# A change to a kernel

A Trainium2 kernel in raw Bass. Each change is traced through the code before it is run; then its result is given, and at the end why.

## The inputs

From the reference program:

~~~python
D_MODEL = 1024
BATCH = 1
SEQ = 1024
DEPTH = 1
N_META = 16
NORM_EPS = 1e-6
RWKV_HEADS = 16
RWKV_HEAD_DIM = 64
RWKV_WIDTH = RWKV_HEADS * RWKV_HEAD_DIM
DECAY_LORA = 64
AAA_LORA = 64
GATE_LORA = 128
RWKV_GN_EPS = 64e-5
RWKV_COLS = 3 * RWKV_WIDTH + DECAY_LORA + AAA_LORA + GATE_LORA
DIFF_HEADS = 8
DIFF_HEAD_DIM = 64
DIFF_V_DIM = 2 * DIFF_HEAD_DIM
DIFF_QK_WIDTH = DIFF_HEADS * 2 * DIFF_HEAD_DIM
DIFF_V_WIDTH = DIFF_HEADS * DIFF_V_DIM
DIFF_COLS = 2 * DIFF_QK_WIDTH + DIFF_V_WIDTH
ROPE_THETA = 500000.0
ROPE_DIM = DIFF_HEAD_DIM // 4
Q_BLOCK = 128
GATE_COLS = 2 * D_MODEL
IN_COLS = RWKV_COLS + DIFF_COLS + GATE_COLS
N_GROUPS = 4
EXPERTS_PER_GROUP = 8
N_EXPERTS = N_GROUPS * EXPERTS_PER_GROUP
TOP_K = 2
EXPERT_FF = 512
MOE_BLOCK = 128
kernel_name = 'hybrid_rwkv7_diffattn_hmoe'
~~~

The reference program's inputs, by name, type and shape:

~~~text
x: float32 [1, 1024, 1024]
meta_tokens: float32 [16, 1024]
norm1_w: float32 [1, 1024]
w_in: float32 [1, 1024, 8448]
rwkv_mu: float32 [1, 3328]
rwkv_w0: float32 [1, 1024]
rwkv_w2: float32 [1, 64, 1024]
rwkv_a0: float32 [1, 1024]
rwkv_a2: float32 [1, 64, 1024]
rwkv_g2: float32 [1, 128, 1024]
rwkv_k_k: float32 [1, 1024]
rwkv_k_a: float32 [1, 1024]
rwkv_r_k: float32 [1, 16, 64]
rwkv_ln_w: float32 [1, 1024]
rwkv_ln_b: float32 [1, 1024]
q_norm_w: float32 [1, 64]
k_norm_w: float32 [1, 64]
lambda_q1: float32 [1, 64]
lambda_k1: float32 [1, 64]
lambda_q2: float32 [1, 64]
lambda_k2: float32 [1, 64]
diff_subln_w: float32 [1, 128]
w_branch_rwkv: float32 [1, 1024, 1024]
w_branch_diff: float32 [1, 1024, 1024]
w_out: float32 [1, 1024, 1024]
norm2_w: float32 [1, 1024]
router_group_w: float32 [1, 1024, 4]
router_group_b: float32 [1, 4]
router_expert_w: float32 [1, 1024, 32]
router_expert_b: float32 [1, 32]
expert_w_gate: float32 [1, 32, 1024, 512]
expert_w_up: float32 [1, 32, 1024, 512]
expert_w_down: float32 [1, 32, 512, 1024]
~~~

## The kernel

This version passes the check below. Parts that the changes do not touch are left out, as marked.

~~~python
import math
from contextlib import ExitStack
import numpy as np
import concourse.bass as bass
from concourse import mybir
F32 = mybir.dt.float32
F32R = mybir.dt.float32r
I32 = mybir.dt.int32
BF16 = mybir.dt.bfloat16
U32 = mybir.dt.uint32
ALU = mybir.AluOpType
ACT = mybir.ActivationFunctionType
AX = mybir.AxisListType
META, SEQ, D = 16, 1024, 1024
T = META + SEQ
TT = 104
NT = T // TT
TC = 52
# ... lines 19 to 21 left out
RH, RD = 16, 64
# ... lines 23 to 26 left out
DH, DD = 8, 64
# ... lines 28 to 30 left out
OPEN = 16
# ... lines 32 to 38 left out
    for _ in range(n):
        nc.tensor.matmul(out, c.ident[:], c.ident[:], start=True, stop=True)
class Chain:
    def __init__(self, eng, sem, start=0):
        self.eng, self.sem, self.n = eng, sem, start
# ... lines 44 to 47 left out
def scope(nc, st):
    def sb(name, shape, dt=F32):
        return st.enter_context(nc.sbuf_tensor(name, shape, dt))
    def ps(name, shape):
        return st.enter_context(nc.psum_tensor(name, shape, F32))
    sems = []
    def sem(name, first=OPEN):
        sems.append((nc.alloc_semaphore(name), first))
        return sems[-1][0]
    def begin():
        nc.all_engine_barrier()
        opening = [(x, first) for x, first in sems if first]
        for n, (x, first) in enumerate(opening):
            (nc.gpsimd, nc.tensor, nc.vector, nc.scalar)[n % 4].sem_inc(x, first)
        return st.enter_context(nc.Block())
    st.callback(lambda: nc.clear_and_free_semaphores([x for x, _ in sems]))
    return sb, ps, sem, begin
def constants(nc, c):
    with ExitStack() as st:
        sb, ps, sem, begin = scope(nc, st)
        zeroed = sem("ident_zeroed")
        block = begin()
        @block.gpsimd
        def _(pool):
            nc.gpsimd.memset(c.eps[:], EPS).then_inc(zeroed, 1)
            nc.gpsimd.memset(c.ident[:], 0.0).then_inc(zeroed, 1)
            pool.wait_ge(zeroed, 2 + OPEN)
            nc.gpsimd.affine_select(out=c.ident[:], in_=c.ident[:], compare_op=ALU.not_equal, fill=1.0,
                                    base=0, pattern=[[-1, 128]], channel_multiplier=1).then_inc(zeroed, 1)
            pool.wait_ge(zeroed, 3 + OPEN)
def norm1(nc, c):
    with ExitStack() as st:
        sb, ps, sem, begin = scope(nc, st)
# ... lines 81 to 90 left out
        u_done, t_done, high, low = sem("n1_u_done"), sem("n1_t_done"), sem("n1_high"), sem("n1_low")
        padded, early_in = sem("n1_padded"), sem("n1_early_in")
        block = begin()
        here = lambda t: slice(t * TT, (t + 1) * TT)
        @block.gpsimd
        def _(pool):
            for x in (c.uH, c.uL):
                nc.gpsimd.memset(x[:, :, T:TP].bitcast(F32), 0.0).then_inc(padded, 1)
            pool.wait_ge(padded, 2 + OPEN)
# ... lines 100 to 102 left out
        def _(sp):
            sp.dma_start(h[0:META, 0, :], c.meta_tokens).then_inc(h_in[0], 16)
            sp.dma_start(h[META:TT, 0, :], c.x[0, 0:TT - META, :]).then_inc(h_in[0], 16)
            sp.dma_start(w[:], c.norm1_w.to_broadcast([TT, D])).then_inc(w_in, 16)
            for t in range(1, NT):
                sp.dma_start(h[:, t, :], c.x[0, t * TT - META:(t + 1) * TT - META, :]).then_inc(h_in[t], 16)
            w_v = c.w_in.rearrange("o (p k) f -> p (o k) f", k=KD)
            for j in range(2):
                lora = 3 * D + 128 * j
                sp.dma_start(c.fw[:, j], w_v[:, :, lora:lora + 128]).then_inc(early_in, 16)
            sp.wait_ge(early_in, 32 + OPEN)
        @block.scalar
        def _(act):
            def spread(t):
                act.wait_ge(h_in[t], (32 if t == 0 else 16) + OPEN)
                nc.scalar.activation(sq[:], h[:, t, :], ACT.Square, accum_out=ms[:, t:t + 1]).then_inc(sq_done, 1)
                act.wait_ge(sq_done, t + 1 + OPEN)
                nc.scalar.activation(rs[:, t:t + 1], ms[:, t:t + 1], ACT.Sqrt, bias=c.eps[0:TT, :], scale=1.0 / D).then_inc(rs_done, 1)
            spread(0)
            spread(1)
            for t in range(NT):
                if t + 2 < NT:
                    spread(t + 2)
                act.wait_ge(t_done, t + 1 + OPEN)
                nc.scalar.copy(wide(c.uH, t), turned(t)).then_inc(high, 1)
        @block.vector
        def _(dve):
# ... lines 130 to 138 left out
            for t in range(NT):
# ... lines 140 to 142 left out
                nc.vector.tensor_tensor(wide(c.uL, t), turned(t), wide(c.uH, t), ALU.subtract).then_inc(low, 1)
            dve.wait_ge(low, NT + OPEN)
        @block.tensor
        def _(pe):
            for t in range(NT):
                pe.wait_ge(u_done, t + 1 + OPEN)
                if t >= 4:
                    pe.wait_ge(low, t - 3 + OPEN)
                for k in range(KD):
                    last = nc.tensor.transpose(pt[:, t % 4, k // 4, (k % 4) * TT:(k % 4 + 1) * TT],
                                               h[:, t, k::KD], c.ident[0:TT, 0:TT])
                last.then_inc(t_done, 1)
# ... lines 155 to 159 left out
def project_recurrent(nc, c):
    with ExitStack() as st:
        sb, ps, sem, begin = scope(nc, st)
# ... lines 163 to 166 left out
        wH = sb("pf_wH", [128, 2, KD, 128], F32R)
# ... lines 168 to 192 left out
        wa = sb("pf_wa", [128, 2, 128])
# ... lines 194 to 200 stand in the diff
        high = [sem(f"pf_high{s}") for s in range(2)]
        low = [sem(f"pf_low{s}") for s in range(2)]
# ... lines 203 to 209 stand in the diff
        KINDS = ("wa", "g", "ss", "bs")
# ... lines 211 to 215 left out
        block = begin()
        half = lambda h: slice(64 * h, 64 * h + 64)
# ... lines 218 to 230 left out
        def share(n):
# ... lines 232 to 235 left out
            return q(m, p), rest[:, m, p:p + 1]
# ... lines 237 to 243 stand in the diff
                tt(kh[:], kp[:], Pi[:], ALU.mult).then_inc(prep_pool, 1)
                pool.wait_ge(prep_dve, dv(p, "kk"))
                pool.wait_ge(wide_read["wa"], 6 * p + 6 + OPEN)
                if p > 0:
                    pool.wait_ge(stored[BHAT], 16 * p + OPEN)
                tt(b_[:], kk[:], a[:, p % 2, :], ALU.mult).then_inc(prep_pool, 1)
                pool.wait_ge(prep_pool, po(p, "b"))
                tt(b_[:], b_[:], Pi[:], ALU.mult).then_inc(prep_pool, 1)
        @block.sync
        def _(sp):
            row = lambda ap: ap.rearrange("o (f p) -> (o f) p", p=128)
            mu = c.rwkv_mu
            def load(n):
                s = n % 2
                if n >= 2:
                    sp.wait_ge(low[s], n // 2 + OPEN)
# ... lines 260 to 276 left out
            for j, src in enumerate((mu[:, 0:D], mu[:, D:2 * D], mu[:, 2 * D:3 * D], c.rwkv_w0, c.rwkv_a0,
                                     c.rwkv_k_k, c.rwkv_k_a, c.rwkv_r_k.rearrange("o h d -> o (h d)"))):
                sp.dma_start(rows_[NF * j:NF * j + NF, :], row(src)).then_inc(consts, 16)
# ... lines 280 to 283 left out
            sp.dma_start(rows_[NF * NP:NF * NP + 2, :], row(mu[:, 3 * D:RWKV_COLS])).then_inc(consts, 16)
# ... lines 285 to 294 stand in the diff
                for k, js in ((4, (KHAT,)), (5, (KAP, RHAT)), (6, (VAL, GATED, BHAT, BONUS))):
# ... lines 296 to 303 left out
                store(NF - 1, x)
# ... lines 305 to 311 stand in the diff
        @block.tensor
        def _(pe):
# ... lines 314 to 354 left out
            def multiply(n):
                s = n % 2
                p, slot = pair_of(n)
                pe.wait_ge(low[s], n // 2 + 1 + OPEN)
# ... lines 359 to 387 left out
        def _(act):
# ... lines 389 to 430 left out
            def gate(p):
# ... lines 432 to 468 left out
        def _(dve):
            tt, ts, stt = nc.vector.tensor_tensor, nc.vector.tensor_scalar, nc.vector.scalar_tensor_tensor
# ... lines 471 to 474 left out
            def mix(n):
                p, j = pair_of(n)
                dve.wait_ge(evicted, n + 1 + OPEN)
                dst = lo[:, j, :] if p < 0 else (mk, mr, v)[j][:]
                if p > 0 and j == 1:
                    dve.wait_ge(wide_done["bs"], 3 * p + OPEN)
                if p > 0 and j == 2:
                    dve.wait_ge(stored[VAL], 16 * p + OPEN)
                tt(dst, xs[:, n % 2, 0:T], xo[:, n % 2, 0:T], ALU.add).then_inc(mixed, 1)
# ... lines 484 to 573 left out
def project_heads(nc, c):
    NB = 2 * D // 512
    G = 512 // DD
    with ExitStack() as st:
        sb, ps, sem, begin = scope(nc, st)
        w = c.hw
        wH = sb("ph_wH", [128, 2, KD, 512], F32R)
# ... lines 581 to 599 left out
        low = sem("ph_low")
# ... lines 601 to 614 left out
        block = begin()
# ... lines 616 to 618 left out
        UNITS = [(blk, t) for blk in range(NB + 2) for t in range(TILES[blk])]
        QK = sum(TILES[:NB])
        rows = lambda t: TS if t < NS else META
# ... lines 622 to 625 left out
        def _(sp):
            for j, src in enumerate((c.q_norm_w, c.k_norm_w)):
                sp.dma_start(nw[:, j, :], src.to_broadcast([TS, DD])).then_inc(tables, 16)
            sp.dma_start(cos[:], c.rope_cos).then_inc(tables, 16)
            sp.dma_start(sin[:], c.rope_sin).then_inc(tables, 16)
            for j in range(2):
                sp.dma_start(c.gw[:, j], w_v[:, :, GATE_COL + 128 * j:GATE_COL + 128 * j + 128]).then_inc(early_in, 16)
            for blk in range(1, NB + 2):
                at = DIFF_COL + 512 * blk
                for k in range(KD):
                    sp.wait_ge(low, KD * (blk - 1) + k + 1 + OPEN)
                    sp.dma_start(w[:, k], w_v[:, k, at:at + 512]).then_inc(w_ready[k], 16)
            sp.wait_ge(early_in, 32 + OPEN)
        def multiply(pe, b, t, slot, blk=None):
# ... lines 640 to 677 left out
        def _(act):
            def stage(x):
                blk, t = UNITS[x]
# ... lines 681 to 748 left out
        def _(pool):
            pool.wait_ge(tables, 64 + OPEN)
            ch = Chain(pool, rope_step)
            for x, (blk, t) in enumerate(UNITS[:QK]):
                n = rows(t)
                pool.wait_ge(normed, x + 1 + OPEN)
                q3 = qn[0:n, x % 2, :].rearrange("p (g d) -> p g d", g=G)
                h = ROPE // 2
                cs = cos[0:n, t, :].unsqueeze(1).to_broadcast([n, G, ROPE])
                sn = sin[0:n, t, :].unsqueeze(1).to_broadcast([n, G, ROPE])
                ch(nc.gpsimd.tensor_tensor(ra[0:n], q3[:, :, 0:ROPE], cs, ALU.mult))
                ch(nc.gpsimd.tensor_tensor(rb[0:n, :, 0:h], q3[:, :, h:ROPE], sn[:, :, 0:h], ALU.mult))
                ch(nc.gpsimd.tensor_tensor(rb[0:n, :, h:ROPE], q3[:, :, 0:h], sn[:, :, h:ROPE], ALU.mult))
                nc.gpsimd.tensor_tensor(q3[:, :, 0:ROPE], ra[0:n], rb[0:n], ALU.add).then_inc(roped, 1)
                pool.wait_ge(roped, x + 1 + OPEN)
def attention(nc, c):
    with ExitStack() as st:
        sb, ps, sem, begin = scope(nc, st)
# ... lines 767 to 789 left out
        wH = sb("at_wH", [128, 2, KD, 128], F32R)
        wL = sb("at_wL", [128, 2, KD, 128], F32R)
        gev = sb("at_gev", [128, 2, 512])
        bank = ps("at_bank", [128, 8 * 512])
# ... lines 794 to 797 left out
        mask_made, cleared = sem("at_mask_made"), sem("at_cleared")
# ... lines 799 to 803 left out
        mixed = sem("at_mixed")
# ... lines 805 to 815 left out
        block = begin()
# ... lines 817 to 841 left out
        def _(sp):
# ... lines 843 to 846 left out
            def load(h):
# ... lines 848 to 852 left out
                rows = c.vD.rearrange("n p d -> (n p) d")[:, h * 128:(h + 1) * 128]
# ... lines 854 to 887 left out
        def _(pool):
            nc.gpsimd.memset(v[:, :, 0, :], 0.0).then_inc(cleared, 1)
            nc.gpsimd.memset(a[:, :, 0:LEAD], 0.0).then_inc(cleared, 1)
            nc.gpsimd.memset(maskf[:], 0.0).then_inc(mask_made, 1)
            pool.wait_ge(mask_made, 1 + OPEN)
            nc.gpsimd.affine_select(out=maskf[:], in_=maskf[:], compare_op=ALU.is_ge, fill=-3.0e38,
                                    base=0, pattern=[[-1, TS]], channel_multiplier=1).then_inc(mask_made, 1)
# ... lines 895 to 1006 left out
            def mix(u):
                s, m = u % 2, keys(u)
                dve.wait_ge(exped, 2 * u + 2 + OPEN)
                ch(nc.vector.reciprocal(rden[:, u % 4, :], den[:, u % 4, :]))
                ch(nc.vector.tensor_scalar(rel[:, s:s + 1], rden[:, u % 4, 1:2], den[:, u % 4, 0:1], nlam[:], ALU.mult, ALU.mult))
                if u >= 2:
                    dve.wait_ge(pv_done, u - 1 + OPEN)
                nc.vector.scalar_tensor_tensor(out=a[:, s, LEAD:LEAD + m], in0=e[:, s, 1, 0:m],
                                               scalar=rel[:, s:s + 1], in1=e[:, s, 0, 0:m],
                                               op0=ALU.mult, op1=ALU.add).then_inc(mixed, 1)
# ... lines 1017 to 1090 left out
PX = 64 + TC
# ... lines 1092 to 1099 left out
    rows = src.rearrange("o (d e h p) f -> e p (o d) h f", e=2, h=2, p=RD)
# ... lines 1101 to 1103 left out
def rwkv(nc, c):
    with ExitStack() as st:
        sb, ps, sem, begin = scope(nc, st)
# ... lines 1107 to 1131 left out
        G = sb("rw_G", [128, 2, 2, TC])
# ... lines 1133 to 1135 left out
        S = sb("rw_S", [128, 2, 2, RD])
        SP = sb("rw_SP", [128, 2, RD])
        bank = ps("rw_bank", [128, 8, 512])
# ... lines 1139 to 1145 left out
        block = begin()
        mm, tr = nc.tensor.matmul, nc.tensor.transpose
        half = lambda h: slice(64 * h, 64 * h + 64)
        here = lambda h: slice(64 * h, 64 * h + TC)
# ... lines 1150 to 1389 left out
        def _(act):
            def solve(ch, n):
# ... lines 1392 to 1394 left out
                two = bank[0:PX, bx, 0:2 * TC].rearrange("p (e t) -> p e t", e=2)
# ... lines 1396 to 1449 left out
            zero = lambda b, n: nc.scalar.mul(bank[:, b, 0:n], c.eps[:].to_broadcast([128, n]), 0.0)
# ... lines 1451 to 1494 left out
        def _(dve):
            tt, ts = nc.vector.tensor_tensor, nc.vector.tensor_scalar
# ... lines 1497 to 1567 left out
NE = NG * EG
FF = 512
SLOTS = 128
OVER = 2 * SEQ // (SLOTS + 1)
NBLK = NE + OVER
BIG = 1.0e30
TS = 128
NS = SEQ // TS
# ... lines 1576 to 1579 left out
def merge_branches(nc, c):
    with ExitStack() as st:
        sb, ps, sem, begin = scope(nc, st)
# ... lines 1583 to 1592 left out
        wH = sb("mb_wH", [128, 2, KD, 128], F32R)
# ... lines 1594 to 1596 left out
        bank = ps("mb_bank", [128, 8, 512])
# ... lines 1598 to 1605 left out
        w_high, w_low = sem("mb_w_high"), sem("mb_w_low")
        o_squared, ms_done, rs_done, ri_done = (sem("mb_" + n) for n in ("o_squared", "ms_done", "rs_done", "ri_done"))
        o_normed, o_turned, o_high, o_low = (sem("mb_o_" + n) for n in ("normed", "turned", "high", "low"))
        product, opened, gated, summed = sem("mb_product"), sem("mb_opened"), sem("mb_gated"), sem("mb_summed")
        block = begin()
# ... lines 1611 to 1665 left out
        def _(pool):
            pool.wait_ge(*normed("mean"))
            nc.gpsimd.tensor_tensor(Y, Y, over_heads(0), ALU.subtract).then_inc(n_pool, 1)
            pool.wait_ge(*normed("rin"))
            nc.gpsimd.tensor_tensor(Yq, Y, over_heads(3), ALU.mult).then_inc(n_pool, 1)
        @block.tensor
        def _(pe):
            def rows(q, k, parts=(0, 1)):
                aH, aL = (yH, yL) if q < KD else (oH, oL)
                for n in parts:
                    cols = slice(n * 512, (n + 1) * 512)
                    last = three(nc, bank[:, 2 * (q % 2) + n, :], wH[:, q % 2, k, :], wL[:, q % 2, k, :],
                                 aH[:, k, cols], aL[:, k, cols], k == 0, k == KD - 1)
                if k == KD - 1 and n == 1:
                    last.then_inc(product, 1)
# ... lines 1681 to 1812 left out
        def _(dve):
# ... lines 1814 to 1837 left out
            def gate(q):
# ... lines 1839 to 1910 left out
def output_and_route(nc, c):
    NR = NG + NE
    with ExitStack() as st:
        sb, ps, sem, begin = scope(nc, st)
# ... lines 1915 to 1926 left out
        bank = ps("or_bank", [128, 8, 512])
# ... lines 1928 to 1941 left out
        h_out = [sem(f"or_h_out{s}") for s in range(2)]
        u_out = [sem(f"or_u_out{s}") for s in range(2)]
        first_high, first_low = sem("or_first_high"), sem("or_first_low")
        block = begin()
        @block.sync
        def _(sp):
            for s in range(2):
                sp.dma_start(h[:, s, :], c.x[0, s * TS:(s + 1) * TS, :]).then_inc(h_in[s], 16)
            sp.dma_start(n2[:], c.norm2_w.to_broadcast([TS, D])).then_inc(w_in, 16)
            sp.dma_start(wr[:, :, 0:NG], c.router_group_w.rearrange("o (k p) e -> p (o k) e", p=128)).then_inc(w_in, 16)
            sp.dma_start(wr[:, :, NG:NR], c.router_expert_w.rearrange("o (k p) e -> p (o k) e", p=128)).then_inc(w_in, 16)
            sp.dma_start(c.bias[:, 0:NG], c.router_group_b.to_broadcast([TS, NG])).then_inc(early_in, 16)
            sp.dma_start(c.bias[:, NG:], c.router_expert_b.to_broadcast([TS, NE])).then_inc(early_in, 16)
            for t in range(NS):
                s, m = t % 2, t // 2
                if 2 <= t < 5:
                    sp.dma_start(c.wx[0][:, t - 2].rearrange("p (k f) -> p k f", k=KD if t < 4 else FF // 128),
                                 expert_weights(c, 0)[t - 2]).then_inc(early_in, 16)
                if t >= 2:
                    sp.wait_ge(normed, t - 1 + OPEN)
# ... lines 1962 to 1968 stand in the diff
                sp.wait_ge(h_out[s], 16 * NS // 2 + OPEN)
# ... lines 1970 to 1972 left out
        def _(pool):
            nc.gpsimd.iota(c.iota[:], pattern=[[1, SLOTS]], base=0, channel_multiplier=0,
# ... lines 1975 to 1981 stand in the diff
            pool.wait_ge(made, 5 + OPEN)
            nc.gpsimd.affine_select(out=c.lt[:], in_=c.lt[:], compare_op=ALU.is_gt, fill=0.0, base=0,
                                    pattern=[[1, TS]], channel_multiplier=-1).then_inc(made, 1)
            pool.wait_ge(made, 6 + OPEN)
# ... lines 1986 to 2031 left out
        def _(dve):
            def m_split(t):
                dve.wait_ge(m_high, t + OPEN)
                nc.vector.tensor_tensor(mL[:, t % 2], c.mT[:, :, t * TS:(t + 1) * TS], mH[:, t % 2], ALU.subtract).then_inc(m_low, 1)
            ch = Chain(dve, vec)
            for j in range(4):
                ks = slice(2 * j, 2 * j + 2)
                dve.wait_ge(first_high, j + 1 + OPEN)
                nc.vector.tensor_tensor(mL[:, 0, ks], c.mT[:, ks, 0:TS], mH[:, 0, ks], ALU.subtract).then_inc(first_low, 1)
# ... lines 2041 to 2058 left out
        def _(act):
            def m_split(t):
                if t >= 2:
                    act.wait_ge(product, t - 1 + OPEN)
                nc.scalar.copy(mH[:, t % 2], c.mT[:, :, t * TS:(t + 1) * TS]).then_inc(m_high, 1)
            def move(t):
                s = t % 2
                act.wait_ge(turned, t + 1 + OPEN)
                nc.scalar.copy(uT[:, s, :].rearrange("p (b n) -> p b n", b=2), bank[:, 4:6, :]).then_inc(moved, 1)
            def keep(t):
                act.wait_ge(logits, t + 1 + OPEN)
                nc.scalar.copy(c.logits[:, t, :], bank[:, 6, 0:NR]).then_inc(kept, 1)
            for j in range(4):
                ks = slice(2 * j, 2 * j + 2)
                nc.scalar.copy(mH[:, 0, ks], c.mT[:, ks, 0:TS]).then_inc(first_high, 1)
            m_split(1)
            for t in range(NS):
# ... lines 2076 to 2081 left out
                nc.scalar.activation(rs[:, s:s + 1], ms[:, s:s + 1], ACT.Sqrt, bias=c.eps[:],
                                     scale=1.0 / D).then_inc(rs_done, 1)
# ... lines 2084 to 2093 left out
def experts(nc, c):
    with ExitStack() as st:
# ... lines 2096 to 2101 stand in the diff
        xTL = sb("ex_xTL", [128, 2, KD, SLOTS], F32R)
        sg = sb("ex_sg", [SLOTS, FF])
        hid = sb("ex_hid", [SLOTS, FF])
# ... lines 2105 to 2107 left out
        wH = sb("ex_wH", [128, 2, KD * FF], F32R)
        wL = sb("ex_wL", [128, 2, KD * FF], F32R)
        bank = ps("ex_bank", [128, 8, 512])
# ... lines 2111 to 2125 stand in the diff
        GATE_BANK = (2, 7)
        EARLY = 6
        UP_BANK = 3
        G, U, DN = range(3)
        rank = lambda j, n: 3 * n + (-1, 1, 3)[j]
        ORANK = 3 * NE
        raw = lambda j, s: c.wx[s][:, j]
# ... lines 2133 to 2139 stand in the diff
            n, (flat, used) = math.prod(shape), rooms[t]
            rooms[t][1] += n
# ... lines 2142 to 2147 left out
        oh1, oh2 = scratch(Y, NS, NE), scratch(Y, NS, NE)
        sm = scratch(Y, 10, NS)
# ... lines 2150 to 2155 stand in the diff
        def _(sp):
            def reload(j, s, n, r):
                sp.wait_ge(w_low, 2 * r + 2 + OPEN)
# ... lines 2159 to 2169 left out
            reload(U, 0, n, rank(U, n))
            reload(G, 1, n + 1, rank(G, n + 1))
# ... lines 2172 to 2181 stand in the diff
            def overflow(n):
                if n == OVER:
                    return
                sp.reg_load(used, c.over[0:1, 1, n:n + 1])
                with sp.If_ne(used, 0):
                    sp.reg_load(expert, c.over[0:1, 0, n:n + 1])
                    sp.wait_ge(w_low, 2 * (ORANK + 3 * n) + OPEN)
# ... lines 2189 to 2193 left out
        @block.gpsimd
        def _(pool):
# ... lines 2196 to 2206 stand in the diff
                if n == OVER:
                    return
                pool.reg_load(used, c.over[0:1, 1, n:n + 1])
# ... lines 2210 to 2215 stand in the diff
            nc.tensor.matmul(out, aH, bH, start=first, stop=False)
            nc.tensor.matmul(out, aL, bH, start=False, stop=False)
            return nc.tensor.matmul(out, aH, bL, start=False, stop=last)
        def turn_x(pe, s, n, times):
            pe.wait_ge(gathered[s], 16 * times + 16)
# ... lines 2221 to 2223 left out
            last.then_inc(x_turned, 1)
        def into_hidden(pe, out, s, r, w, ks=range(KD)):
            for k in ks:
                if k % 4 == 0:
                    pe.wait_ge(w_low, 2 * r + k // 4 + 1 + OPEN)
                last = three(out, xTH[:, s, k, :], xTL[:, s, k, :], wH[:, w, k * FF:(k + 1) * FF],
                             wL[:, w, k * FF:(k + 1) * FF], k == 0, k == KD - 1)
                if k % 4 == 3:
                    last.then_inc(w_used, 1)
        def gate(pe, s, n, r, w, ks=range(KD)):
            if ks[0] == 0:
                pe.wait_ge(x_low, n + 1 + OPEN)
                pe.wait_ge(mixed, n - 1 + OPEN)
            into_hidden(pe, bank[:, GATE_BANK[s], :], s, r, w, ks)
        def up(pe, s, n, r, w):
            pe.wait_ge(mixed, n + OPEN)
            into_hidden(pe, bank[:, UP_BANK, :], s, r, w)
        def turn_h(pe, n):
            pe.wait_ge(mixed, n + 1 + OPEN)
            for k in range(FK):
                last = nc.tensor.transpose(bank[:, 4, k * 128:(k + 1) * 128], hid[:, k::FK], c.ident[:])
# ... lines 2245 to 2251 stand in the diff
                    for o in range(2):
                        cols = slice(k * D + o * 512, k * D + (o + 1) * 512)
                        last = three(bank[:, 5 + o, :], hTH[:, k, :], hTL[:, k, :], wH[:, w, cols], wL[:, w, cols],
                                     k == 0, k == FK - 1)
                last.then_inc(w_used, 1)
        def place(pe):
# ... lines 2258 to 2263 left out
            nc.tensor.matmul(PC, c.ones[:], pre[:, NS - 1, :], start=False, stop=True).then_inc(ranked, 1)
            keep_awake(nc, c, bank[:, UP_BANK, 0:128], 42)
            for n in range(2 * NS):
                if n % NS == 0:
# ... lines 2268 to 2273 stand in the diff
            keep_awake(nc, c, bank[:, UP_BANK, 0:128], 26)
            turn_x(pe, 0, 0, 0)
            keep_awake(nc, c, bank[:, UP_BANK, 0:128], 8)
# ... lines 2277 to 2282 stand in the diff
                    gate(pe, 1 - s, n + 1, rank(G, n + 1), s, range(EARLY))
                    turn_h(pe, n)
                    gate(pe, 1 - s, n + 1, rank(G, n + 1), s, range(EARLY, KD))
# ... lines 2286 to 2312 left out
        def _(act):
            def high(j, s, h, r, w, times, free):
                act.wait_ge(w_in[j][s], 16 * (times + s) + OPEN)
                act.wait_ge(w_used, free + OPEN)
                part = slice(h * HALF, (h + 1) * HALF)
                nc.scalar.copy(wH[:, w, part], raw(j, s)[:, part]).then_inc(w_high, 1)
            def split(j, s, h, r, w, times):
                high(j, s, h, r, w, times, 2 * (r - 2) + h + 1)
            def move_x(s, n):
                act.wait_ge(x_turned, n + 1 + OPEN)
                nc.scalar.copy(xTH[:, s].rearrange("p (b k) t -> p b (k t)", b=2), bank[:, 0:2, :]).then_inc(x_high, 1)
# ... lines 2324 to 2339 stand in the diff
            nc.scalar.activation(ge, ge, ACT.Exp).then_inc(g_exp, 1)
# ... lines 2341 to 2351 left out
            with act.Fori(0, NE // 2 - 1) as i:
                for s in range(2):
# ... lines 2354 to 2356 left out
                    split(U, 1 - s, 1, rank(U, n + 1), s, i + s)
                    open_gate(1 - s, n + 1, rank(G, n + 1))
# ... lines 2359 to 2365 stand in the diff
            split(U, 1, 0, rank(U, n + 1), 0, i)
# ... lines 2367 to 2377 stand in the diff
                if n == OVER:
                    return
                act.reg_load(used, c.over[0:1, 1, n:n + 1])
                with act.If_ne(used, 0):
# ... lines 2382 to 2385 left out
                    for h in range(2):
                        high(U, 0, h, r + 1, 1, n + NE // 2, 2 * r)
                    for h in range(2):
# ... lines 2389 to 2401 stand in the diff
                dve.wait_ge(w_high, 2 * r + h + 1 + OPEN)
                part = slice(h * HALF, (h + 1) * HALF)
                nc.vector.tensor_tensor(wL[:, w, part], raw(j, s)[:, part], wH[:, w, part], ALU.subtract).then_inc(w_low, 1)
            def low_x(s, n):
                dve.wait_ge(x_high, n + 1 + OPEN)
                flat = lambda t: t[:, s].rearrange("p (b k) t -> p b (k t)", b=2)
                nc.vector.tensor_tensor(flat(xTL), bank[:, 0:2, :], flat(xTH), ALU.subtract).then_inc(x_low, 1)
            def low_h(n):
                dve.wait_ge(h_high, n + 1 + OPEN)
# ... lines 2411 to 2422 stand in the diff
                over_g = lambda a: a.unsqueeze(2).to_broadcast([TS, NS, NG])
                over_e = lambda a: a.unsqueeze(2).to_broadcast([TS, NS, NE])
                iot = lambda n: c.iota[:, 0:n].unsqueeze(1).to_broadcast([TS, NS, n])
# ... lines 2426 to 2435 left out
                tt(ge, gl, over_g(r(M_)), ALU.subtract).then_inc(shifted, 1)
# ... lines 2437 to 2446 left out
                dve.sem_inc(o_ready, 1)
                tt(r(DF), r(M2), r(M1), ALU.subtract).then_inc(shifted, 1)
# ... lines 2449 to 2468 left out
                two = [TS, 2 * NS, NB2]
# ... lines 2470 to 2485 left out
                ch(ts(r(DEN), r(E2), 1.0, None, ALU.add))
                ch(tt(r(DEN), r(DEN), r(GSUM), ALU.mult))
# ... lines 2488 to 2495 stand in the diff
                ob = sg[:, 0:OVER * NE].rearrange("p (o e) -> p o e", o=OVER)
                of = hid[:, 0:2 * OVER].rearrange("p (a o) -> p a o", a=2)
# ... lines 2498 to 2502 left out
                ch(ts(of[:, 0, :], of[:, 0, :], float(NE - 1), None, ALU.min))
                nc.vector.tensor_copy(c.over[:], of[0:1, :, :]).then_inc(over_ready, 1)
                dve.wait_ge(over_ready, 1 + OPEN)
# ... lines 2506 to 2511 stand in the diff
            low_x(1, 1)
            for h in range(2):
                low(G, 1, h, rank(G, 1), 0)
# ... lines 2515 to 2541 stand in the diff
                    return
                dve.reg_load(used, c.over[0:1, 1, n:n + 1])
                with dve.If_ne(used, 0):
                    r = ORANK + 3 * n
                    low_x(0, n + NE)
                    for j in range(3):
                        for h in range(2):
# ... lines 2549 to 2587 stand in the diff
    c.meta_tokens = ins["meta_tokens"]
# ... lines 2589 to 2623 left out
    c.out = out
# ... lines 2625 to 2633 stand in the diff
    with ExitStack() as st:
        sb = lambda name, shape, dt=F32: st.enter_context(nc.sbuf_tensor(name, shape, dt))
        c.ident = sb("ident", [128, 128])
# ... lines 2637 to 2643 stand in the diff
        constants(nc, c)
        with ExitStack() as st2:
# ... lines 2646 to 2661 left out
        with ExitStack() as st2:
# ... lines 2663 to 2670 left out
            if upto >= 5:
# ... lines 2672 to 2678 left out
                if upto >= 6:
                    output_and_route(nc, c)
        with ExitStack() as st2:
# ... lines 2682 to 2689 stand in the diff
    ang = np.arange(T, dtype=np.float32)[:, None] * freq[None, :].astype(np.float32)
# ... lines 2691 to 2724 left out
~~~

## The check

Each version is built for the chip and then run in the instruction-level simulator with its race detector on. The run must end, and the outputs must be finite and agree with the reference within bounds. A version can fail by a data race, a semaphore race, a deadlock, NaN or inf, wrong values, a read of memory that it has not written, or a refusal by the build. The simulator fills memory that was never written with NaN and refuses most reads of bytes that still belong to an earlier tile.

## Change 1, to the kernel above

~~~diff
--- before.py
+++ after.py
@@ -194,7 +194,6 @@
         g2 = sb("pf_g2", [128, 2, 128])
         ones = sb("pf_ones", [128, 128])
         ones_row = sb("pf_ones_row", [128, TC])
-        zero = sb("pf_zero", [SLOTS, D])
         acc = ps("pf_acc", [128, 2, 3, 512])
         wide = ps("pf_wide", [128, 2, 512])
         w_ready = [sem(f"pf_w_ready{s}") for s in range(2)]
@@ -203,7 +202,7 @@
         product = [sem(f"pf_product{s}") for s in range(2)]
         evicted = sem("pf_evicted")
         mixed, gate_out = sem("pf_mixed"), sem("pf_gate_out")
-        zeroed, cleared, head_in = sem("pf_zeroed"), sem("pf_cleared"), sem("pf_head_in")
+        head_in = sem("pf_head_in")
         consts, par_turned, par_read, made = sem("pf_consts"), sem("pf_par_turned"), sem("pf_par_read"), sem("pf_made")
         lora = sem("pf_lora")
         wa_in, g2_in = [sem(f"pf_wa_in{z}") for z in range(2)], [sem(f"pf_g2_in{z}") for z in range(2)]
@@ -237,7 +236,6 @@
         @block.gpsimd
         def _(pool):
             tt = nc.gpsimd.tensor_tensor
-            nc.gpsimd.memset(zero[:], 0.0).then_inc(zeroed, 1)
             for p in range(NF):
                 pool.wait_ge(prep_act, ac(p, "Pi"))
                 pool.wait_ge(prep_dve, dv(p, "kp"))
@@ -285,10 +283,6 @@
             load_lora(0)
             load_lora(1)
             for n in range(2, NTILE + 1):
-                if n == 8:
-                    sp.wait_ge(zeroed, 1 + OPEN)
-                    for x in range(NE, NBLK):
-                        sp.dma_start(c.yD[x * SLOTS:(x + 1) * SLOTS, :], zero[:]).then_inc(cleared, 16)
                 load(n)
                 if n == NTILE:
                     sp.dma_start(c.hw[:], w_v[:, :, DIFF_COL:DIFF_COL + 512]).then_inc(head_in, 16)
@@ -305,7 +299,6 @@
             sp.wait_ge(evicted, LASTG + 1 + OPEN)
             sp.dma_start(c.pT[RT + GT - 1, :, META:], xs[:, LASTG % 2, 1 + META:1 + T]).then_inc(gate_out, 16)
             sp.wait_ge(gate_out, 16 + OPEN)
-            sp.wait_ge(cleared, 16 * OVER + OPEN)
             sp.wait_ge(head_in, 16 + OPEN)
             for j in range(7):
                 sp.wait_ge(stored[j], 16 * NF + OPEN)
@@ -1962,7 +1955,7 @@
                     sp.wait_ge(h_out[s], 16 * m + OPEN)
                     sp.dma_start(h[:, s, :], c.x[0, t * TS:(t + 1) * TS, :]).then_inc(h_in[s], 16)
                 sp.wait_ge(added, t + 1 + OPEN)
-                sp.dma_start(c.h2D[t], h[:, s, :]).then_inc(h_out[s], 16)
+                sp.dma_start(c.out[0, t * TS:(t + 1) * TS, :], h[:, s, :]).then_inc(h_out[s], 16)
                 sp.wait_ge(normed, t + 1 + OPEN)
                 sp.dma_start(c.u2D[t * TS:(t + 1) * TS, :], u[:, s, :]).then_inc(u_out[s], 16)
             for s in range(2):
@@ -1975,7 +1968,7 @@
                            allow_small_or_imprecise_dtypes=True).then_inc(made, 1)
             nc.gpsimd.iota(c.thr[:], pattern=[[0, NE], [SLOTS, 8]], base=SLOTS, channel_multiplier=0,
                            allow_small_or_imprecise_dtypes=True).then_inc(made, 1)
-            nc.gpsimd.iota(c.tid[:], pattern=[[TS, NS]], base=0, channel_multiplier=1,
+            nc.gpsimd.iota(c.tid[:], pattern=[[TS, NS]], base=SEQ, channel_multiplier=1,
                            allow_small_or_imprecise_dtypes=True).then_inc(made, 1)
             nc.gpsimd.memset(c.ones[:], 1.0).then_inc(made, 1)
             nc.gpsimd.memset(c.lt[:], 1.0).then_inc(made, 1)
@@ -2096,6 +2089,9 @@
         sb, ps, sem, begin = scope(nc, st)
         NB2 = NBLK + NBLK % 2
         idx = sb("ex_idx", [SLOTS, NB2], U32)
+        to = sb("ex_to", [SLOTS, NB2], U32)
+        pad = sb("ex_pad", [SLOTS, NB2])
+        share = sb("ex_share", [SLOTS, NB2])
         inc = sb("ex_inc", [128, NE])
         x = sb("ex_x", [SLOTS, 2, D])
         xTH = sb("ex_xTH", [128, 2, KD, SLOTS], F32R)
@@ -2111,15 +2107,15 @@
         gathered = [sem(f"ex_gathered{s}", 0) for s in range(2)]
         w_in = [[sem(f"ex_w{j}_in{s}") for s in range(2)] for j in "gud"]
         w_high, w_low, w_used = sem("ex_w_high"), sem("ex_w_low"), sem("ex_w_used")
-        over_stored, rows_in = sem("ex_over_stored"), sem("ex_rows_in")
+        rows_in, scattered = sem("ex_rows_in", 0), sem("ex_scattered", 0)
+        share_split, shared, share_ready, to_ready = (sem("ex_" + k) for k in ("share_split", "shared", "share_ready", "to_ready"))
         vec, shifted, g_exp, e2_exp = sem("ex_vec"), sem("ex_shifted"), sem("ex_g_exp"), sem("ex_e2_exp")
         o_ready, ranked, placed, found, idx_ready = (sem("ex_" + k) for k in ("o_ready", "ranked", "placed", "found", "idx_ready"))
         over_ready = sem("ex_over_ready")
         x_turned, x_high, x_low = sem("ex_x_turned"), sem("ex_x_high"), sem("ex_x_low")
-        opened, silu, mixed = sem("ex_opened"), sem("ex_silu"), sem("ex_mixed")
+        silu, mixed = sem("ex_silu"), sem("ex_mixed")
         h_turned, h_high, h_low = sem("ex_h_turned"), sem("ex_h_high"), sem("ex_h_low")
-        y_moved = sem("ex_y_moved")
-        y_out = [sem(f"ex_y_out{s}") for s in range(2)]
+        y_added = sem("ex_y_added")
         block = begin()
         FK = FF // 128
         HALF = KD * FF // 2
@@ -2133,7 +2129,7 @@
         def load(sp, j, s, e):
             sp.dma_start(raw(j, s).rearrange("p (k f) -> p k f", k=KD if j < 2 else FK),
                          expert_weights(c, e)[j]).then_inc(w_in[j][s], 16)
-        PR, PC, PI = bank[:, 4, 0:NS * NE], bank[:, 5, 0:NE], bank[:, 6, 0:NB2]
+        PR, PC, PI, PS = bank[:, 4, 0:NS * NE], bank[:, 5, 0:NE], bank[:, 6, 0:NB2], bank[:, 5, 64:64 + NB2]
         rooms = [[t[:].rearrange("p s d -> p (s d)"), 0] for t in (x, y)]
         X, Y = 0, 1
         def scratch(t, *shape):
@@ -2150,6 +2146,8 @@
         sf, blk = scratch(Y, 3, 2 * NS), scratch(Y, 2 * NS, NB2)
         here = wL[:, 1, 0:2 * NS * SLOTS].rearrange("p (n r) -> p n r", r=SLOTS)
         there = wL[:, 1, 2 * NS * SLOTS:2 * NS * (SLOTS + NB2)].rearrange("p (n b) -> p n b", b=NB2)
+        shH, shL = (wH[:, 1, h * 2 * NS * NB2:(h + 1) * 2 * NS * NB2].rearrange("p (n b) -> p n b", b=NB2) for h in range(2))
+        gH, gL = (wH[:, 1, 4 * NS * NB2 + h * 2 * NS:4 * NS * NB2 + (h + 1) * 2 * NS] for h in range(2))
         M_, GSUM, GI, M1, I1, M2, I2, DF, E2, DEN = range(10)
         WHOLE = 1.5 * 2.0 ** 23
         @block.sync
@@ -2172,10 +2170,6 @@
             reload(DN, 0, n, rank(DN, n))
             reload(U, 1, n + 1, rank(U, n + 1))
             reload(DN, 1, n + 1, rank(DN, n + 1))
-            sp.wait_ge(w_low, 2 * rank(U, NE - 1) + 2 + OPEN)
-            sp.dma_start(c.wx[1][:, 0:2].rearrange("p a w -> p (a w)").rearrange("p (n d) -> p n d", d=D),
-                         c.h2D.rearrange("n p d -> p n d")).then_inc(rows_in, 16)
-            sp.wait_ge(rows_in, 16 + OPEN)
             sp.wait_ge(over_ready, 1 + OPEN)
             expert = sp.alloc_register("ex_sp_expert")
             used = sp.alloc_register("ex_sp_used")
@@ -2196,11 +2190,29 @@
             def gather(n):
                 s = n % 2 if n < NE else 0
                 pool.indirect_dma_start(x[:, s, :], None, c.u2D, bass.IndirectOffsetOnAxis(ap=idx[:, n:n + 1], axis=0)).then_inc(gathered[s], 16)
+            def rows(n):
+                pool.indirect_dma_start(y[:, n % 2, :], None, c.out[0], bass.IndirectOffsetOnAxis(ap=idx[:, n:n + 1], axis=0)).then_inc(rows_in, 16)
+            def scatter(n):
+                pool.wait_ge(y_added, n + 1 + OPEN)
+                pool.indirect_dma_start(c.out[0], bass.IndirectOffsetOnAxis(ap=to[:, n:n + 1], axis=0), y[:, n % 2, :], None,
+                                        bounds_check=SEQ - 1, oob_is_err=False).then_inc(scattered, 16)
+                pool.wait_ge(scattered, 16 * n + 16)
             pool.wait_ge(idx_ready, 1 + OPEN)
+            gather(0)
+            gather(1)
+            pool.wait_ge(share_split, 1 + OPEN)
+            pool.wait_ge(to_ready, 1 + OPEN)
+            rows(0)
+            for n in range(2, 4):
+                pool.wait_ge(x_turned, n - 1 + OPEN)
+                gather(n)
             for n in range(NE):
-                if n >= 2:
-                    pool.wait_ge(x_turned, n - 1 + OPEN)
-                gather(n)
+                if n + 4 < NE:
+                    pool.wait_ge(x_turned, n + 3 + OPEN)
+                    gather(n + 4)
+                scatter(n)
+                if n + 1 < NE:
+                    rows(n + 1)
             pool.wait_ge(over_ready, 1 + OPEN)
             used = pool.alloc_register("ex_pool_used")
             def overflow(n):
@@ -2210,6 +2222,8 @@
                 with pool.If_ne(used, 0):
                     pool.wait_ge(x_turned, n + NE + OPEN)
                     gather(n + NE)
+                    rows(n + NE)
+                    scatter(n + NE)
                     overflow(n + 1)
             overflow(0)
         def three(out, aH, aL, bH, bL, first, last):
@@ -2245,7 +2259,7 @@
             last.then_inc(h_turned, 1)
         def project(pe, n, r, w):
             pe.wait_ge(h_low, n + 1 + OPEN)
-            pe.wait_ge(y_moved, n + OPEN)
+            pe.wait_ge(y_added, n + OPEN)
             for h in range(2):
                 pe.wait_ge(w_low, 2 * r + h + 1 + OPEN)
                 for k in range(2 * h, 2 * h + 2):
@@ -2268,6 +2282,11 @@
                     pe.wait_ge(placed, n // NS + 1 + OPEN)
                 last = nc.tensor.matmul(PI, here[:, n, :], there[:, n, :], start=(n == 0), stop=(n == 2 * NS - 1))
             last.then_inc(found, 1)
+            pe.wait_ge(share_split, 1 + OPEN)
+            for n in range(2 * NS):
+                nc.tensor.matmul(PS, here[:, n, :], shH[:, n, :], start=(n == 0), stop=False)
+                last = nc.tensor.matmul(PS, here[:, n, :], shL[:, n, :], start=False, stop=(n == 2 * NS - 1))
+            last.then_inc(shared, 1)
         @block.tensor
         def _(pe):
             place(pe)
@@ -2277,6 +2296,7 @@
             gate(pe, 0, 0, 0, 0)
             turn_x(pe, 1, 1, 0)
             up(pe, 0, 0, rank(U, 0), 1)
+            pe.wait_ge(share_ready, 1 + OPEN)
             with pe.Fori(0, NE // 2 - 1) as i:
                 for s in range(2):
                     n = 2 * i + s
@@ -2324,16 +2344,10 @@
             def open_gate(s, n, r):
                 act.wait_ge(w_used, 2 * r + 2 + OPEN)
                 act.wait_ge(mixed, n + OPEN)
-                nc.scalar.activation(sg[:], bank[:, GATE_BANK[s], :], ACT.Sigmoid).then_inc(opened, 1)
+                nc.scalar.activation(sg[:], bank[:, GATE_BANK[s], :], ACT.Silu).then_inc(silu, 1)
             def move_h(n):
                 act.wait_ge(h_turned, n + 1 + OPEN)
                 nc.scalar.copy(hTH[:].rearrange("p k t -> p (k t)"), bank[:, 4, :]).then_inc(h_high, 1)
-            def move_y(s, n, times, r):
-                act.wait_ge(w_used, 2 * r + 2 + OPEN)
-                act.wait_ge(y_out[s], 16 * times + OPEN)
-                nc.scalar.copy(y[:, s, :].rearrange("p (o f) -> p o f", o=2), bank[:, 5:7, :]).then_inc(y_moved, 1)
-                act.wait_ge(y_moved, n + 1 + OPEN)
-                act.dma_start(c.yD[bass.ds(n * SLOTS, SLOTS), :], y[:, s, :]).then_inc(y_out[s], 16)
             for h in range(2):
                 split(G, 0, h, 0, 0, 0)
             act.wait_ge(shifted, 1 + OPEN)
@@ -2359,7 +2373,6 @@
                     move_x(s, n + 2)
                     for h in range(2):
                         split(G, s, h, rank(G, n + 2), 1 - s, i + 1)
-                    move_y(s, n, i, rank(DN, n))
                     for h in range(2):
                         split(DN, 1 - s, h, rank(DN, n + 1), s, i + s)
             n, i = NE - 2, NE // 2 - 1
@@ -2367,11 +2380,9 @@
             move_h(n)
             split(U, 1, 1, rank(U, n + 1), 0, i)
             open_gate(1, n + 1, rank(G, n + 1))
-            move_y(0, n, i, rank(DN, n))
             for h in range(2):
                 split(DN, 1, h, ORANK - 1, 1, i)
             move_h(n + 1)
-            move_y(1, n + 1, i, ORANK - 1)
             act.wait_ge(over_ready, 1 + OPEN)
             used = act.alloc_register("ex_act_used")
             def overflow(n):
@@ -2389,13 +2400,8 @@
                         high(DN, 0, h, r + 2, 0, n + NE // 2, 2 * r + 2)
                     open_gate(0, n + NE, r)
                     move_h(n + NE)
-                    move_y(0, n + NE, n + NE // 2, r + 2)
-                    act.wait_ge(y_out[0], 16 * (n + NE // 2 + 1) + OPEN)
-                    act.sem_inc(over_stored, 1)
                     overflow(n + 1)
             overflow(0)
-            for s in range(2):
-                act.wait_ge(y_out[s], 16 * NE // 2 + OPEN)
         @block.vector
         def _(dve):
             def low(j, s, h, r, w):
@@ -2411,12 +2417,16 @@
                 flat = lambda t: t[:].rearrange("p k t -> p (k t)")
                 nc.vector.tensor_tensor(flat(hTL), bank[:, 4, :], flat(hTH), ALU.subtract).then_inc(h_low, 1)
             def mix(s, n, r):
-                dve.wait_ge(opened, n + 1 + OPEN)
+                dve.wait_ge(silu, n + 1 + OPEN)
                 dve.wait_ge(h_turned, n + OPEN)
-                nc.vector.tensor_tensor(hid[:], bank[:, GATE_BANK[s], :], sg[:], ALU.mult).then_inc(silu, 1)
-                dve.wait_ge(silu, n + 1 + OPEN)
                 dve.wait_ge(w_used, 2 * r + 2 + OPEN)
-                nc.vector.tensor_tensor(hid[:], bank[:, UP_BANK, :], hid[:], ALU.mult).then_inc(mixed, 1)
+                nc.vector.tensor_tensor(hid[:], bank[:, UP_BANK, :], sg[:], ALU.mult).then_inc(mixed, 1)
+            def add_y(n, r):
+                dve.wait_ge(w_used, 2 * r + 2 + OPEN)
+                dve.wait_ge(rows_in, 16 * n + 16)
+                row = y[:, n % 2, :].rearrange("p (o f) -> p o f", o=2)
+                nc.vector.scalar_tensor_tensor(out=row, in0=bank[:, 5:7, :], scalar=share[:, n:n + 1], in1=row,
+                                               op0=ALU.mult, op1=ALU.add).then_inc(y_added, 1)
             def route():
                 tt, ts, red = nc.vector.tensor_tensor, nc.vector.tensor_scalar, nc.vector.tensor_reduce
                 ch = Chain(dve, vec)
@@ -2488,8 +2498,17 @@
                 ch(nc.vector.reciprocal(c.gate[:, 0, :], r(DEN)))
                 ch(tt(c.gate[:, 1, :], c.gate[:, 0, :], r(E2), ALU.mult))
                 dve.wait_ge(found, 1 + OPEN)
-                nc.vector.tensor_copy(idx[:], PI).then_inc(idx_ready, 1)
-                ch(nc.vector.tensor_copy(c.sidx[:].rearrange("p j t -> p (j t)"), sf[:, 0, :]))
+                ts(idx[:], PI, float(SEQ), -float(SEQ), ALU.max, ALU.add).then_inc(idx_ready, 1)
+                gates = c.gate[:].rearrange("p j t -> p (j t)")
+                per = lambda a: a.unsqueeze(2).to_broadcast(two)
+                ch(nc.vector.tensor_copy(gH, gates))
+                ch(tt(gL, gates, gH, ALU.subtract))
+                ch(tt(shH, blk, per(gH), ALU.mult))
+                ch(tt(shL, blk, per(gL), ALU.mult))
+                dve.sem_inc(share_split, 1)
+                ch(ts(pad[:], PI, 1.0, 4.0 * SEQ, ALU.is_lt, ALU.mult))
+                nc.vector.scalar_tensor_tensor(out=to[:], in0=PI, scalar=-float(SEQ), in1=pad[:],
+                                               op0=ALU.add, op1=ALU.add).then_inc(to_ready, 1)
                 return ch
             def spill(ch):
                 ts, tt = nc.vector.tensor_scalar, nc.vector.tensor_tensor
@@ -2506,6 +2525,8 @@
             ch = route()
             for h in range(2):
                 low(G, 0, h, 0, 0)
+            dve.wait_ge(shared, 1 + OPEN)
+            nc.vector.tensor_copy(share[:], PS).then_inc(share_ready, 1)
             low_x(0, 0)
             for h in range(2):
                 low(U, 0, h, rank(U, 0), 1)
@@ -2515,27 +2536,30 @@
             low(DN, 0, 0, rank(DN, 0), 1)
             mix(0, 0, rank(U, 0))
             low(DN, 0, 1, rank(DN, 0), 1)
-            with dve.Fori(0, NE // 2 - 1) as i:
-                for s in range(2):
-                    n = 2 * i + s
-                    low_h(n)
-                    for h in range(2):
-                        low(U, 1 - s, h, rank(U, n + 1), s)
-                    low_x(s, n + 2)
-                    for h in range(2):
-                        low(G, s, h, rank(G, n + 2), 1 - s)
-                    low(DN, 1 - s, 0, rank(DN, n + 1), s)
-                    mix(1 - s, n + 1, rank(U, n + 1))
-                    low(DN, 1 - s, 1, rank(DN, n + 1), s)
+            dve.wait_ge(share_ready, 1 + OPEN)
+            for n in range(NE - 2):
+                s = n % 2
+                low_h(n)
+                for h in range(2):
+                    low(U, 1 - s, h, rank(U, n + 1), s)
+                low_x(s, n + 2)
+                for h in range(2):
+                    low(G, s, h, rank(G, n + 2), 1 - s)
+                add_y(n, rank(DN, n))
+                low(DN, 1 - s, 0, rank(DN, n + 1), s)
+                mix(1 - s, n + 1, rank(U, n + 1))
+                low(DN, 1 - s, 1, rank(DN, n + 1), s)
             n = NE - 2
             low_h(n)
             for h in range(2):
                 low(U, 1, h, rank(U, n + 1), 0)
             low(DN, 1, 0, ORANK - 1, 1)
+            add_y(n, rank(DN, n))
             mix(1, n + 1, rank(U, n + 1))
             low(DN, 1, 1, ORANK - 1, 1)
             low_h(n + 1)
             spill(ch)
+            add_y(n + 1, ORANK - 1)
             used = dve.alloc_register("ex_dve_used")
             def overflow(n):
                 if n == OVER:
@@ -2549,39 +2573,9 @@
                             low(j, 0, h, r + j, j % 2)
                     mix(0, n + NE, r + 1)
                     low_h(n + NE)
+                    add_y(n + NE, r + 2)
                     overflow(n + 1)
             overflow(0)
-def combine(nc, c):
-    with ExitStack() as st:
-        sb, ps, sem, begin = scope(nc, st)
-        h = c.wx[1][:, 0:2].rearrange("p a w -> p (a w)").rearrange("p (n d) -> p n d", d=D)
-        y = sb("co_y", [TS, NS, 2, D])
-        y_in = [sem(f"co_y_in{t}", 0) for t in range(NS)]
-        half = sem("co_half")
-        summed = sem("co_summed")
-        out = sem("co_out")
-        block = begin()
-        @block.gpsimd
-        def _(pool):
-            for t in range(NS):
-                for j in range(2):
-                    pool.indirect_dma_start(y[:, t, j, :], None, c.yD,
-                                            bass.IndirectOffsetOnAxis(ap=c.sidx[:, j, t:t + 1], axis=0)).then_inc(y_in[t], 16)
-        @block.vector
-        def _(dve):
-            for t in range(NS):
-                dve.wait_ge(y_in[t], 32)
-                nc.vector.scalar_tensor_tensor(out=h[:, t, :], in0=y[:, t, 0, :], scalar=c.gate[:, 0, t:t + 1], in1=h[:, t, :],
-                                               op0=ALU.mult, op1=ALU.add).then_inc(half, 1)
-                dve.wait_ge(half, t + 1 + OPEN)
-                nc.vector.scalar_tensor_tensor(out=h[:, t, :], in0=y[:, t, 1, :], scalar=c.gate[:, 1, t:t + 1], in1=h[:, t, :],
-                                               op0=ALU.mult, op1=ALU.add).then_inc(summed, 1)
-        @block.sync
-        def _(sp):
-            for t in range(NS):
-                sp.wait_ge(summed, t + 1 + OPEN)
-                sp.dma_start(c.out[0, t * TS:(t + 1) * TS, :], h[:, t, :]).then_inc(out, 16)
-            sp.wait_ge(out, 16 * NS + OPEN)
 def build(nc, ins, out, cst, upto=99, skip_at=False):
     c = Shared()
     c.x = ins["x"]
@@ -2625,9 +2619,7 @@
     dram = lambda name, shape, dt=F32: nc.dram_tensor(name, shape, dt, kind="Internal").ap()
     c.qkT = dram("s_qkT", [2 * DH, 128, T])
     c.vD = dram("s_v", [NT, TT, D])
-    c.h2D = dram("s_h2", [NS, TS, D])
     c.u2D = dram("s_u2", [SEQ, D])
-    c.yD = dram("s_y", [NBLK * SLOTS, D])
     c.oD = dram("s_o", [NS, TS, D])
     c.pT = dram("s_pT", [RT + GT, 128, T])
     c.rwD = dram("s_rw", [NF, 7, 128, T])
@@ -2637,7 +2629,6 @@
         c.eps = sb("eps", [128, 1])
         c.logits = sb("logits", [TS, NS, NG + NE])
         c.gate = sb("gate", [TS, 2, NS])
-        c.sidx = sb("sidx", [TS, 2, NS], U32)
         c.over = sb("over", [1, 2, OVER], I32)
         c.Pend = sb("Pend", [128, NF, NCH])
         c.ln = sb("ln", [128, 2, NF])
@@ -2682,8 +2673,6 @@
             c.wx.append(st2.enter_context(nc.sbuf_tensor("wx1", [128, 3, KD * FF], F32)))
             if upto >= 8:
                 experts(nc, c)
-            if upto >= 9:
-                combine(nc, c)
 def rope_tables():
     half = ROPE // 2
     freq = np.exp(np.float32(-math.log(THETA)) * np.arange(half, dtype=np.float32) * np.float32(2.0) / np.float32(ROPE))
~~~

### Trace

1. Hunks in order. Constants: NS=8; NE=32 (4×8), OVER=2048//129=15, NBLK=47, NB2=48.
- project_recurrent (5 hunks): `zero`, `zeroed`, `cleared` and the `yD` clearing are removed.
- output_and_route: `h` goes to `c.out`; `tid` base becomes 1024.
- experts: new SBUF `to`, `pad`, `share`; semaphores `rows_in` and `scattered` (start 0), `share_split`, `shared`, `share_ready`, `to_ready`, `y_added`.
- `PS` = bank 5, columns 64:112; `shH`, `shL`, `gH`, `gL` sit in `wH[:, 1]`.
- SP loses the `h2D` load and two waits.
- Pool: `rows`, `scatter`, reordered gathers, overflow too.
- PE: `project` waits `y_added`; PS matmuls; wait `share_ready`.
- ACT: Silu; `move_y` and the `y_out` waits removed.
- DVE: single-op `mix`, `add_y`, new `idx`/`to`/`share`, loop unrolled.
- `combine`, `h2D`, `yD`, `sidx` removed.

2. project_recurrent. The memset, its wait, the DMAs and the `cleared` wait leave together. `yD` has no printed user left.

3. Indices. A filled slot gives PI = 1024+token, an empty one 0. `idx` = max(PI,1024)−1024: token, or row 0. `pad` = 4096 where PI<1. `to` = PI−1024+pad: token 5 gives 5, an empty slot gives 3072 > `bounds_check=SEQ - 1` and is skipped. `there` is float32r and must hold up to 2047, 11 significant bits against 10 before; the Trainium skill does not say the float32r width. Each DVE op takes one PSUM tensor input, outputs are SBUF. `pad` is chained before `to` reads it, provided `Chain.__call__` (left out) increments and waits.

4. Shares. `gates` is flattened `(j t)`, the order in which `sidx` mapped onto `sf[:, 0, :]`, and `blk` has the same 16 rows. Offsets in `wH[:, 1]`: shH 0:768, shL 768:1536, gH 1536:1552, gL 1552:1568, disjoint and inside 4096. All four are written under these names before PE's `wait_ge(share_split, 1 + OPEN)`. PS[slot, block] sums here·(blk·gate), the gate of the token in that slot, 0 when empty.

5. Does anything overwrite `wH[:, 1]` or `here` early? `here` lives in `wL[:, 1]`; `low(U, 0, h, ..., 1)` comes after `dve.wait_ge(shared, 1 + OPEN)`, which covers it. ACT's first write to `wH[:, 1]` is the split of U0, r=1: free = −2+h+1, a wait for 15 or 16, met at once. Ordering therefore needs an earlier ACT wait on `x_turned`, which PE raises in `turn_x(pe, 0, 0, 0)` after `place`; the Trainium skill ("TensorE: Matmul & The Clock Gate") states that matmuls end in program order. Whether `move_x(0, 0)` precedes that split lies in lines 2341 to 2351, left out. The printed lines show no conflict.

6. PSUM banks. The PS group's `start` clears bank 5 bits; PC (columns 0:32) does not accumulate afterwards, and DVE's chained route work ends before `share_split`. DVE reads PI in bank 6 while PE writes bank 5: different banks. The `share` copy reads bank 5 while PE works in banks 3, 0, 1, 2. `project` writes 5 and 6 only after `pe.wait_ge(share_ready, 1 + OPEN)`. `project(n+1)` waits `y_added` ≥ n+1+16, the end of `add_y(n)`; `add_y(n)` waits `w_used` ≥ 2·rank(DN,n)+2, for n=0 8+16, the second half of project 0. Both directions are held.

7. `y` as scratch. `rows(0)` writes `y[:, 0]`, where `oh1`, `sm`, `blk` live. It follows `share_split`, raised after the last read of `blk`; `pad` and `to` read only PI and `pad`. Clean.

8. Pool loop by hand. gather 0, 1; rows 0; `x_turned` ≥17 then gather 2 (slot 0, turn 0 done); ≥18 then gather 3. n=0: ≥19 (turn 2), gather 4 into slot 0; scatter 0 waits `y_added` 17, then `scattered` 16; rows 1. n=15: ≥34 (turn 17), gather 19 into slot 1; `scattered` 256. n=27: gather 31. n=31: scatter, `scattered` 512, no rows. `rows(n+1)` starts only after scatter n has landed, so the read-modify-write of `c.out` is serial and the `y` slot is free. One DMA is in flight per `rows_in` and `scattered`, since rows n+1 follows `y_added` n+1, which follows the wait for 16n+16. Tokens in one block are distinct, so scatter destinations are unique.

9. Can the chain lock? `add_y(n)` needs rows n, issued at the end of pool trip n−1, which needs turn n+1 and `add_y(n-1)`. Turn n+1 needs gather n+1, issued in trip n−3 or the prologue. On DVE, `low(G, ..., rank(G, n + 2))` already needs ACT's split with free = 2(3n+3)+h+1, the use of DN(n), so `add_y(n)` adds no later PE dependency. Tail: `low(DN, 1, 0, 95)` needs `w_used` 187, project 30, which needs `add_y(29)` from the loop. `add_y(30)` waits 188; project 31 waits `y_added` 31; `spill` raises `over_ready` before `add_y(31)`, which waits 192. No cycle appears; PE's loop body is partly left out.

10. Overflow. Pool: gather, `rows(32)` after `scattered` 512, scatter waits `y_added` 33+16. DVE `add_y(32, 98)` waits `w_used` 198 and `rows_in` 528; column 32+n ≤ 46 < 48. Counts agree.

11. Silu and `mix`. `open_gate` waits `mixed` ≥ n before rewriting `sg`, whose only reader is the op that raises `mixed`. `gate(n)` waits `mixed` ≥ n−1, so mix n−2 and hence Silu n−2 on that bank are done. `mix` keeps `h_turned` for `hid` and `w_used` for bank 3. up·silu(gate) equals the former product.

12. Removed waits. `move_y` waited `w_used` 2(3n+3)+2; the next split waits 2(3n+4)+h+1, which is later. In the tail free = 186+h+1 guards half h of slot 1 against project 30. SP's dropped `w_low` 190 is dominated by the overflow wait for 192. The last scatter is waited on Pool; the `c.out` stores are waited by `h_out` before the barrier.

13. SBUF. Growth is 3×192−64 = 512 bytes per partition. Printed tensors: wx1 49152, wH+wL 65536, x, xTH, xTL 24576, sg+hid 4096; `wx[0]`, `y`, `hTH`/`hTL` by their use add 49152+8192+4096, giving 204800. Small ones (idx, to, pad, share 768, inc 128, ident 512, logits 1152, iota, ones, lt 1536, thr 1024, Pend, ln, gate, over, bias about 1100) reach about 211000, under roughly 212992. Several declarations are left out, so the total is not exact.

14. Weighing. No fault follows from the printed lines. The riskiest visible access is the gather and scatter of `c.out`, closed by `pool.wait_ge(scattered, 16 * n + 16)`. Open items, in order met: the thin SBUF margin at build, then ACT's overwrite of `shH`/`shL`, which rests on left-out ordering, then float32r exactness of 2047. The forecast is a pass.

Verdict before the run: it passes the check (chance of passing: 69 in 100).

### Result

The version passed the check. It also gave the right result on a Trainium2 chip.

## Why change 1 passed

A near version failed with a data race:

~~~text
PsumBankConflict: PSUM bank conflict (core 0): DVE READ(ex_bank) and the earlier PE WRITE(ex_bank) both use PSUM bank 6, partitions 0-31, and nothing orders them: the earlier instruction is PE instruction #15573 and engine DVE is only synchronized with PE instructions through #15555.
Prior Instruction I-29850 :  PE Matmult out=[dt.float32@ex_bank_set+3136:[[4096, 128], [1, 48]]] in=[dt.float32r@ex_wH_set+5248:[[8192, 128], [1, 48]], dt.float32r@ex_wL_set+5120:[[8192, 128], [1, 128]]] start_tensor_calc=False stop_tensor_calc=False tile_size=(128, 128) tile_position=(0, 0) 
[cut]
~~~

From that version to this one:

~~~diff
--- before.py
+++ after.py
@@ -2130,5 +2130,5 @@
             sp.dma_start(raw(j, s).rearrange("p (k f) -> p k f", k=KD if j < 2 else FK),
                          expert_weights(c, e)[j]).then_inc(w_in[j][s], 16)
-        PR, PC, PI, PS = bank[:, 4, 0:NS * NE], bank[:, 5, 0:NE], bank[:, 6, 0:NB2], bank[:, 6, 64:64 + NB2]
+        PR, PC, PI, PS = bank[:, 4, 0:NS * NE], bank[:, 5, 0:NE], bank[:, 6, 0:NB2], bank[:, 5, 64:64 + NB2]
         rooms = [[t[:].rearrange("p s d -> p (s d)"), 0] for t in (x, y)]
         X, Y = 0, 1
~~~

The tightest place is the PSUM bank of `PS`. PE starts the 32 share matmuls after `pe.wait_ge(share_split, 1 + OPEN)`. DVE still reads `PI` twice after `dve.sem_inc(share_split, 1)`, once for `pad` and once for `to`. Its last wait on PE before them is `found`, so these reads run beside the share matmuls.

The rule is in the Trainium skill ("PSUM — Partial Sum Buffer"): two engines on one bank and quadrant at once collide, even on different columns. With `PS` as `bank[:, 5, 64:64 + NB2]` and `PI` in bank 6 the overlap is harmless. The printed DVE read of `PS` follows `dve.wait_ge(shared, 1 + OPEN)`, and `project` writes banks 5 and 6 only after `share_ready`.

The near version had `bank[:, 6, 64:64 + NB2]`. In its message, offset 3136 is 6×512+64, which is that `PS`. Offset 5248 is 4096+768+8×48, `shL[:, 8, :]`, and 5120 is 4096+8×128, `here[:, 8, :]`. That is the 18th share matmul, and #15573 minus #15555 is 18, so #15555 is likely the matmul that raises `found`. The DVE instruction is cut from the message; it is likely the `pad` or the `to` op. A chip run of the near version: not run.

The trace in hindsight. Step 6 decided it: "DVE reads PI in bank 6 while PE writes bank 5". One clause there is false: "DVE's chained route work ends before `share_split`". The chained `pad` op and the `to` op come after it. Step 11 calls the op that raises `mixed` the only reader of `sg`, but `spill` also takes `sg` as scratch for `ob`, in lines partly left out; the overflow `open_gate` rewrites `sg` only after `act.wait_ge(over_ready, 1 + OPEN)`. Step 14 ranked the `c.out` scatter as riskiest, while the bank choice is what the near version broke. Steps 3, 5, 7, 9 and 13 rested partly on left-out lines (`Chain`, ACT's order, other readers of the `y` scratch, PE's loop, undeclared sizes), as did the `PC` reads in step 6. The result settles the SBUF fit, the ordering of `shH`/`shL` as checked, and the indices for these inputs.

To carry over. When a change adds a matmul group in free columns of a PSUM bank, list every VectorE or ScalarE access to that bank between the semaphore that starts the group and the wait on its end. Disjoint columns of one bank and quadrant give no protection.
